# A change to a kernel

A Trainium2 kernel in raw Bass. Each change is traced through the code before it is run; then its result is given, and at the end why.

## The inputs

From the reference program:

~~~python
D_MODEL = 1024
BATCH = 1
SEQ = 512
DEPTH = 1
GLA_HEADS = 4
GLA_DK = 128
GLA_DV = 256
GLA_GATE_RANK = 16
GLA_GATE_NORM = 16.0
GLA_CHUNK = 64
SWA_HEADS = 16
SWA_KV_HEADS = 4
SWA_HEAD_DIM = 64
SWA_WINDOW = 128
SWA_BLOCK = 128
ROPE_THETA = 500000.0
ROPE_DIM = SWA_HEAD_DIM // 4
PEER_HEADS = 8
PEER_NKEYS = 128
PEER_EXPERTS = PEER_NKEYS * PEER_NKEYS
PEER_QDIM = 256
PEER_TOPK = 16
PEER_TOKEN_BLOCK = 128
NORM_EPS = 1e-6
GLA_KW = GLA_HEADS * GLA_DK
GLA_VW = GLA_HEADS * GLA_DV
SWA_QW = SWA_HEADS * SWA_HEAD_DIM
SWA_KVW = SWA_KV_HEADS * SWA_HEAD_DIM
IN_SPLITS = (GLA_KW, GLA_KW, GLA_VW, GLA_VW, GLA_GATE_RANK, SWA_QW, SWA_KVW, SWA_KVW, D_MODEL, D_MODEL)
IN_WIDTH = sum(IN_SPLITS)
IN_SPLIT_POINTS = tuple(int(v) for v in np.cumsum(IN_SPLITS)[:-1])
N_HEADS_A = 8
HEAD_DIM_A = 64
ROPE_DIM_A = HEAD_DIM_A // 4
NOPE_DIM_A = HEAD_DIM_A - ROPE_DIM_A
KV_RANK = 128
IDX_HEADS = 8
IDX_DIM = 32
IDX_ROPE_DIM = IDX_DIM // 4
TOPK_MAX = 256
N_HEADS_B = 8
def setup_inputs(seed=0):
    out = dict(first_inputs(seed))
    for name, value in second_inputs(seed + 1).items():
        if name != "x":
            out[name + "_2"] = value
    return out
def setup_inputs(seed=0):
    import zlib
    import numpy as np
    out = dict(_drawn_inputs(seed))
    spreads = {}
    factors = {'norm_mix_g': 3.385,
     'b_gk': 3.519,
     'gla_norm_g': 6.246,
     'q_norm_g': 8.0,
     'k_norm_g': 8.0,
     'attn_sinks': 64.0,
     'norm_ffn_g': 8.0,
     'w_peer_q': 3.375,
     'peer_sub_keys': 3.372,
     'peer_u': 3.667,
     'peer_v': 3.343,
     'g_mix_2': 3.458,
     'g_kv_2': 28.946,
     'g_out_a_2': 64.0,
     'g_out_b_2': 64.0,
     'g_ffn_2': 37.198}
    for name, (base, spread) in spreads.items():
        noise = np.random.default_rng([zlib.crc32(name.encode()), seed]).standard_normal(out[name].shape)
        drawn = base * np.exp(spread * noise) if base else spread * noise
        out[name] = jnp.asarray(drawn.astype(out[name].dtype))
    for name, factor in factors.items():
        out[name] = (out[name] * factor).astype(out[name].dtype)
    return out
~~~

## The kernel

This version passes the check below. Parts that the changes do not touch are left out, as marked.

~~~python
from contextlib import ExitStack
import numpy as np
import concourse.bass as bass
from concourse import mybir
F32 = mybir.dt.float32
F32R = mybir.dt.float32r
I32 = mybir.dt.int32
U32 = mybir.dt.uint32
ALU = mybir.AluOpType
ACT = mybir.ActivationFunctionType
AX = mybir.AxisListType
T, D = 512, 1024
NB = T // 128
NC = D // 128
EPS = 1e-6
NEG = -1e30
GONE = -3e38
# ... lines 18 to 21 left out
UNIT = 2048
def const_table():
    p = np.arange(128)
    cols, at = [], {}
    def add(name, a):
        a = np.asarray(a, np.float32).reshape(128, -1)
        at[name] = (sum(c.shape[1] for c in cols), a.shape[1])
# ... lines 29 to 31 left out
    same = (p[:, None] // 64) == (p[None, :] // 64)
# ... lines 33 to 37 left out
    add("causal", np.concatenate([np.zeros((128, 384)), np.where(p[None, :] <= p[:, None], 0, NEG)], 1))
    inv = (np.float32(THETA) ** (-np.arange(0, 16, 2, dtype=np.float32) / np.float32(16))).astype(np.float32)
    ang = np.arange(T, dtype=np.float32)[:, None] * inv[None, :]
    add("cos1", np.cos(ang).astype(np.float32).reshape(NB, 128, 8).transpose(1, 0, 2))
    add("sin1", np.sin(ang).astype(np.float32).reshape(NB, 128, 8).transpose(1, 0, 2))
    inv8 = (np.float32(THETA) ** (-np.arange(0, 8, 2, dtype=np.float32) / np.float32(8))).astype(np.float32)
# ... lines 44 to 50 stand in the diff
    return np.concatenate(cols, 1), at
class Tok:
    def __init__(self, sem=None, value=None):
        self.sem, self.value, self.used = sem, value, False
class Queue:
    def __init__(self, sem):
        self.sem, self.items, self.last, self.pending = sem, [], None, []
    def __call__(self, emit, *waits, chain=True):
        waits = [w for w in flat(waits) if w is not None]
        if chain and self.last is not None:
            waits.append(self.last)
# ... lines 62 to 65 left out
        tok = Tok(self.sem)
        self.items.append((emit, waits, tok))
        self.last = tok
        return tok
    def number(self):
        n = 0
        for _, _, tok in self.items:
            if tok.sem is self.sem and tok.used:
                n += 1
                tok.value = n
    def play(self, eng):
        seen = {}
        for emit, waits, tok in self.items:
            need = {}
            for w in waits:
                k = id(w.sem)
                if w.value > need.get(k, (None, 0))[1]:
                    need[k] = (w.sem, w.value)
# ... lines 84 to 88 left out
            if tok.sem is not self.sem:
                ins.then_inc(tok.sem, 16)
            elif tok.used:
                ins.then_inc(self.sem, 1)
def flat(x):
    for y in x:
        if isinstance(y, (list, tuple)):
# ... lines 96 to 102 stand in the diff
        ncst = sum(n for _, n in at.values())
        cst = ctx.enter_context(nc.sbuf_tensor("cst", [128, ncst], F32))
        Xt = ctx.enter_context(nc.sbuf_tensor("xres", [128, NB * D], F32))
        Hh = ctx.enter_context(nc.sbuf_tensor("ht_hi", [128, NC * T], F32R))
        Hl = ctx.enter_context(nc.sbuf_tensor("ht_lo", [128, NC * T], F32R))
        ring = ctx.enter_context(nc.sbuf_tensor("ring", [128, R * UNIT], F32))
        parts = ctx.enter_context(nc.sbuf_tensor("parts", [128, 2 * 2 * UNIT], F32R))
        SCR = 26632
        with nc.sbuf_tensor("scr_parts", [128, SCR], F32R) as scr_r:
            pass
        scr = ctx.enter_context(nc.sbuf_tensor("scr", [128, SCR], F32))
        PSt = ctx.enter_context(nc.psum_tensor("ps", [128, 8 * 512], F32))
        P = Queue(sem("s_pe"))
        A = Queue(sem("s_act"))
        V = Queue(sem("s_dve"))
        G = Queue(sem("s_pool"))
        S = Queue(sem("s_sp"))
        engines = [P, A, V, G]
        def c(name):
            o, n = at[name]
            return cst[:, o:o + n]
        X = Xt[:, :].rearrange("p (b d) -> p b d", b=NB)
        HTh = Hh[:, :].rearrange("p (c t) -> p c t", c=NC)
        HTl = Hl[:, :].rearrange("p (c t) -> p c t", c=NC)
        ident = c("ident")
        one = c("one")
        dma_count = {}
        def dma(s, dst, src, *waits):
            dma_count[id(s)] = dma_count.get(id(s), 0) + 16
            tok = Tok(s, dma_count[id(s)])
            waits = [w for w in flat(waits) if w is not None]
            for w in waits:
                w.used = True
            S.items.append((lambda e: e.dma_start(dst, src), waits, tok))
            return tok
        def barrier(*more):
            toks = [e.last for e in engines if e.last is not None] + [m for m in flat(more)]
            for e in engines:
                e.pending = e.pending + toks
            return toks
        def at_(o, n):
            assert o + n <= SCR
            return scr[:, o:o + n]
# ... lines 146 to 148 left out
        bank_free = [[] for _ in range(8)]
        bank_at = [0]
        held = set()
        def bank():
            while bank_at[0] % 8 in held:
                bank_at[0] += 1
            b = bank_at[0] % 8
            bank_at[0] += 1
            free = bank_free[b]
            bank_free[b] = []
            return b, PSt[:, b * 512:(b + 1) * 512], free
        slot_sem = [sem(f"s_slot{i}") for i in range(R)]
        slot_free = [[] for _ in range(R)]
        slot_open = [True] * R
        part_free = [[] for _ in range(2)]
# ... lines 164 to 169 left out
        def plan_cols(w, a, count, n=256, raw=False):
            for k in range(count):
                planned(NC * n, wcols(w, a + n * k, n), raw=raw)
        def load(m):
            i = m % R
            view = ring[:, i * UNIT:(i + 1) * UNIT]
            toks = [dma(slot_sem[i], dst(view), src, slot_free[i] if k == 0 else [])
# ... lines 177 to 179 left out
        def split(m):
            n, _, raw = plan[m]
            i, view, tl = loaded[m]
# ... lines 183 to 188 left out
            lo = parts[:, (2 * k + 1) * UNIT:(2 * k + 1) * UNIT + n]
# ... lines 190 to 223 left out
        def take_cols(n=256):
            k, (hi, lo), t = take()
            return k, (cview(hi, n), cview(lo, n)), t
        def evac_parts(hi, lo, src, *waits):
            t1 = A(lambda e: e.activation(hi, src, ACT.Copy), *waits, chain=False)
            t2 = V(lambda e: e.tensor_tensor(lo, src, hi.bitcast(F32), ALU.subtract), *waits, t1, chain=False)
# ... lines 230 to 234 left out
        s_x = [sem(f"s_x{b}") for b in range(NB)]
        def load_x(*waits):
            return [dma(s_x[b], X[:, b, :], inp["x"][0, b * 128:(b + 1) * 128, :], waits) for b in range(NB)]
        t_x = load_x()
        s_cst = sem("s_cst")
        t_cst = dma(s_cst, cst[:, :], inp["cst"])
        small_n = [0]
        def small(dst, src, *waits):
            small_n[0] += 1
            return dma(sem(f"s_small{small_n[0]}"), dst, src, *waits)
        def bcast(dst, row, *waits):
            return small(dst, row.partition_broadcast(128), *waits)
        P.pending += [t_cst]
        evac_i = [0]
        def evac(dst, src, *waits):
            evac_i[0] += 1
            if evac_i[0] % 2:
                return A(lambda e: e.activation(dst, src, ACT.Copy), *waits, chain=False)
            return V(lambda e: e.tensor_copy(dst, src), *waits, chain=False)
# ... lines 254 to 257 left out
        def transposes(src, dst, n, *waits, parted=False):
            toks = []
            for j0 in range(0, n, 4):
                k = min(4, n - j0)
                b, ps, free = bank()
                for j in range(j0, j0 + k):
                    t = P(lambda e, j=j, j0=j0, ps=ps: e.transpose(
                        ps[:, (j - j0) * 128:(j - j0 + 1) * 128], src(j), ident),
                        waits, free if j == j0 else [], chain=False)
                pv = ps[:, 0:k * 128].rearrange("p (k t) -> p k t", k=k)
                t = evac_parts(*dst(j0, k), pv, t) if parted else [evac(dst(j0, k), pv, t)]
                bank_free[b] = t
                toks += t
            return toks
        def matmuls(ps, pairs, *waits):
            n = len(pairs)
            for i, (l, r) in enumerate(pairs):
                t = P(lambda e, i=i, l=l, r=r: e.matmul(ps, l, r, start=(i == 0), stop=(i == n - 1)),
                      waits if i == 0 else [], chain=False)
            return t
        def norm_T(gain, shift, o, rows, t_gain, meanwhile=None):
# ... lines 279 to 318 left out
        def cols_major(wv, n0, th, tw):
            b, ps, free = bank()
            t = matmuls(ps, [x for cc in range(NC) for x in three(
                wv[0][:, cc, n0:n0 + 128], wv[1][:, cc, n0:n0 + 128], HTh[:, cc, :], HTl[:, cc, :])], th, tw, free)
            return b, ps, t
        def rows_major(wv, n, blk, th, tw):
            b, ps, free = bank()
            tk = slice(blk * 128, (blk + 1) * 128)
            t = matmuls(ps[:, 0:n], [x for cc in range(NC) for x in three(
                HTh[:, cc, tk], HTl[:, cc, tk], wv[0][:, cc, 0:n], wv[1][:, cc, 0:n])], th, tw, free)
            return b, ps, t
        def cview(v, n):
            return v[:, 0:NC * n].rearrange("p (c n) -> p c n", c=NC)
        def bc(ap, shape):
            return ap.broadcast_to(shape)
        def softmax_T(SS, H, L, PT, mrow, nrow, den, sink, es, logits, pt_free, fill):
            t_e, done = [], []
            def weights(g):
                hs = slice(4 * g, 4 * g + 4)
                t = V(lambda e: e.tensor_reduce(mrow[:, hs], SS[:, hs, :], AX.X, ALU.max), logits(g))
                if sink is not None:
                    t = V(lambda e: e.tensor_tensor(mrow[:, hs], mrow[:, hs], sink[:, hs], ALU.max))
                    V(lambda e: e.tensor_tensor(es[:, hs], sink[:, hs], mrow[:, hs], ALU.subtract))
                t = V(lambda e: e.tensor_scalar(nrow[:, hs], mrow[:, hs], -1.0, None, ALU.mult))
                for h in range(4 * g, 4 * g + 4):
                    t2 = A(lambda e, h=h: e.activation(SS[:, h, :], SS[:, h, :], ACT.Exp, bias=nrow[:, h:h + 1],
                                                       accum_out=den[:, h:h + 1]), t, chain=False)
                if sink is not None:
                    t2 = A(lambda e: e.activation(es[:, hs], es[:, hs], ACT.Exp), t)
                t_e.append(t2)
# ... lines 349 to 355 left out
            def turned(g, t):
                for kt in range(L // 128):
                    b, ps, free = bank()
                    for j in range(4):
                        t2 = P(lambda e, j=j, kt=kt, ps=ps: e.transpose(
                            ps[:, j * 128:(j + 1) * 128], SS[:, 4 * g + j, kt * 128:(kt + 1) * 128], ident), t,
                            free if j == 0 else [], chain=False)
                    bank_free[b] = [A(lambda e, kt=kt, ps=ps: e.activation(
                        PT[:, kt, 4 * g:4 * g + 4, :], ps.rearrange("p (k t) -> p k t", k=4), ACT.Copy), t2, pt_free,
                        chain=False)]
                    done.extend(bank_free[b])
# ... lines 367 to 399 left out
        w1, w2 = inp["w_in"], inp["w_in_2"]
# ... lines 401 to 431 left out
        def row(name):
            return inp[name] if len(inp[name].shape) == 1 else inp[name].rearrange("o d -> (o d)")
        t_g = bcast(at_(0, D), row("norm_mix_g"))
        def gla():
# ... lines 436 to 444 left out
            KE = at_(20480, 2048).rearrange("p (b n) -> p b n", b=NB)
# ... lines 446 to 589 left out
        th, OAT, bar, turn_a = gla()
# ... lines 591 to 629 left out
            def fill():
                next(rest, None)
# ... lines 632 to 690 left out
                def logits(g, n=n, L=L, SSv=SSv, k0=k0, before=before):
                    h0 = 4 * g
                    for par in range(2):
                        b, ps, free = bank()
                        for m in range(2):
                            h = h0 + par + 2 * m
                            t = matmuls(ps[:, m * L:(m + 1) * L],
                                        [(QT2[par * 64:par * 64 + 64, h // 2, n * 128:(n + 1) * 128],
                                          KT2[par * 64:par * 64 + 64, h // 4, k0:k0 + L])], free if m == 0 else [])
                        t = V(lambda e, ps=ps, h0=h0, par=par, L=L, SSv=SSv: e.scalar_tensor_tensor(
                            out=SSv[:, h0 + par:h0 + par + 3:2, :], in0=ps[:, 0:2 * L].rearrange("p (m k) -> p m k", m=2),
                            scalar=0.125, in1=bc(band[:, 256 - L:256].unsqueeze(1), [128, 2, L]),
                            op0=ALU.mult, op1=ALU.add), t, before, chain=False)
                        bank_free[b] = [t]
                    return t
# ... lines 706 to 726 left out
        def join(w1, th, MA, OBT):
            GT = at_(0, 4096).rearrange("p (c t) -> p c t", c=NC)
            MT = at_(4096, 4096).rearrange("p (c t) -> p c t", c=NC)
# ... lines 730 to 765 left out
        rows = join(w1, th, MA, OBT)
# ... lines 767 to 825 left out
        def peer(gain, shift, gate_row, rows, t_gain, keys, nq, aside, later):
# ... lines 827 to 861 left out
            OH = [parts_at(8192 + 2048 * r, 2048).rearrange("p (s q n) -> p s q n", s=4, q=4) for r in range(4)]
            HS = [at_(16384 + 512 * r, 512).rearrange("p (m q i) -> p m q i", m=2, q=2) for r in range(4)]
# ... lines 864 to 909 left out
            def top16(n, src, work, vals, idx, cost, *waits):
                for g in range(n):
                    V(lambda e, g=g: e.max(vals[:, g, 0:8], src[:, g, :]), waits if g == 0 else [], chain=(g == 0))
# ... lines 913 to 926 left out
            def choose():
                t_sc = [scores(tb) for tb in range(NB)]
                turned = None
                for tb in range(NB):
# ... lines 931 to 959 left out
                    for r, src in enumerate((IX[0], IX[1], GA.rearrange("p h k -> p (h k)"))):
                        turned = P(lambda e, r=r, src=src, ps=ps: e.transpose(ps[:, r * 128:(r + 1) * 128], src, ident),
# ... lines 962 to 968 left out
            def spread():
# ... lines 970 to 983 left out
                for u in range(17):
                    for k in range(8):
# ... lines 986 to 1003 left out
                        for m in range(2):
                            b, ps, free = bank()
                            pv = ps.rearrange("p (q s i) -> p q s i", q=2, s=2)
                            for q in range(2):
                                t2 = matmuls(pv[:, q, :, :], [(OH[r][:, 0, 2 * m + q, :], OH[r][:, 2:4, 2 * m + q, :])],
# ... lines 1009 to 1012 left out
                            t3 = A(lambda e, r=r, m=m, pv=pv: e.activation(HS[r][:, m, :, :], pv[:, :, 1, :], ACT.Copy),
# ... lines 1014 to 1042 left out
            while at_u < 2 * NU:
                if at_u == 2 * NU - 6:
                    for _ in aside:
                        pass
                    bar = [P.last, A.last, V.last, G.last, t_ms]
# ... lines 1048 to 1078 left out
            def down(u):
                i, (vh, vl), tw = take()
                vh, vl = [x.rearrange("p (j n) -> p j n", j=2) for x in (vh, vl)]
                for blk in range(NB):
                    for s in range(2):
                        b = 2 * blk + s
                        tk, sl = slice(blk * 128, (blk + 1) * 128), slice(s * 512, (s + 1) * 512)
                        pairs = [x for j in range(2) for x in three(
# ... lines 1087 to 1103 left out
            rows = [[] for _ in range(NB)]
            for blk in range(NB):
                for s in range(2):
                    b = 2 * blk + s
                    ps = PSt[:, b * 512:(b + 1) * 512]
                    xv = X[:, blk, s * 512:(s + 1) * 512]
# ... lines 1110 to 1119 left out
            return rows, after
        def keys1():
            i, v, tw = take()
            return i, (lambda j: v[:, j * 128:(j + 1) * 128]), tw
        def modulation1():
# ... lines 1125 to 1161 stand in the diff
            t_z = G(lambda e: e.memset(WUK, 0.0))
            t_z2 = G(lambda e: e.memset(KRP, 0.0))
            uk = inp["w_uk_2"].rearrange("(j r) n k -> r n j k", r=2)
            t_wuk = [small(WUK[r * 64 + 16:r * 64 + 64], uk[r], t_z) for r in range(2)]
            V(lambda e: e.tensor_copy(PF, POS), t_pos)
# ... lines 1167 to 1186 left out
            def rows_to(dst, n, toks):
                i, (hi, lo), tw = take()
                for blk in range(NB):
                    b, ps, t = rows_major((cview(hi, n), cview(lo, n)), n, blk, th, tw)
                    t = evac(dst[:, blk, :], ps[:, 0:n], t)
                    bank_free[b] = [t]
                    toks.append(t)
                part_free[i] = [P.last]
            rows_to(M2[:, :, 0:256], 256, t_m2)
            rows_to(M2[:, :, 256:448], 192, t_m2)
# ... lines 1197 to 1203 stand in the diff
                t_lat = V(lambda e, blk=blk: e.scalar_tensor_tensor(
                    out=LATN[:, blk, :], in0=M2[:, blk, 0:128], scalar=ssl[:, blk:blk + 1], in1=gkv, op0=ALU.mult,
                    op1=ALU.mult), t, t_gkv, chain=False)
            QAh = QA.rearrange("p b (h d) -> p b h d", h=8)
            IQh = M2[:, :, 144:400].rearrange("p b (h d) -> p b h d", h=8)
# ... lines 1209 to 1213 left out
            t_riq = rope(IQh[:, :, :, 0:4], IQh[:, :, :, 4:8], bc(ci.unsqueeze(2), [128, 4, 8, 4]),
                         bc(si.unsqueeze(2), [128, 4, 8, 4]), tmp4(128, "p (b h j) -> p b h j", b=4, h=8))
            rope(M2[:, :, 128:136], M2[:, :, 136:144], ca, sa, tmp4(32, "p (b j) -> p b j", b=4))
            rope(M2[:, :, 400:404], M2[:, :, 404:408], ci, si, tmp4(16, "p (b j) -> p b j", b=4))
            for r in range(2):
                V(lambda e, r=r: e.tensor_copy(KRP[:, :, 64 * r:64 * r + 16], M2[:, :, 128:144]), t_z2)
            for r in range(4):
                V(lambda e, r=r: e.tensor_copy(IKP[:, :, r, :], M2[:, :, 400:432]), chain=False)
# ... lines 1222 to 1387 stand in the diff
            for blk in range(NB):
                for s in range(2):
                    t = A(lambda e, blk=blk, s=s: e.activation(TB[:, 0, :], MIX[:, blk, 512 * s:512 * s + 512], ACT.Square,
                                                               accum_out=ssm[:, 2 * blk + s:2 * blk + s + 1]))
            t = rstd_of(ssm, 512, t)
            for blk in range(NB):
                for s in range(2):
                    mv = MIX[:, blk, 512 * s:512 * s + 512]
                    t_mx = V(lambda e, blk=blk, s=s, mv=mv: e.scalar_tensor_tensor(
                        out=mv, in0=mv, scalar=ssm[:, 2 * blk + s:2 * blk + s + 1], in1=go[:, 512 * s:512 * s + 512],
                        op0=ALU.mult, op1=ALU.mult), t, t_go, chain=False)
                t_mt = transposes(lambda j, blk=blk: MIX[:, blk, j * 128:(j + 1) * 128],
                                  lambda j0, k, blk=blk: MT[:, j0:j0 + k, blk * 128:(blk + 1) * 128], NC, t_mx)
            t_mt = [A.last, V.last]
            after = modulated(1, 8320, 10368, "g_ffn_2", bar, t_ms)
            rows = {}
            for s in range(4):
                i, v, tw = take()
                w = cview(v, 256)
                for blk in range(NB):
                    b, ps, free = bank()
                    t = matmuls(ps[:, 0:256], [(MT[:, cc, blk * 128:(blk + 1) * 128], w[:, cc, :]) for cc in range(NC)],
                                t_mt, tw, free)
# ... lines 1411 to 1417 stand in the diff
            return rows, after
        rows, (sh2, gs2, t_mod) = mixed(MIX, ga1, bar)
        def keys2():
            kd = at_(8192, 256)
            t = G(lambda e: e.memset(kd, 0.0))
# ... lines 1423 to 1426 left out
        rows, t_gf = peer(gs2, sh2, mod_d[5 * D:6 * D], rows, t_mod, keys2, 8, iter(()), final_gain)
# ... lines 1428 to 1432 left out
        for b in range(NB):
            t_n = V(lambda e, b=b: e.scalar_tensor_tensor(out=X[:, b, :], in0=X[:, b, :], scalar=ssf[:, b:b + 1], in1=gf,
                                                          op0=ALU.mult, op1=ALU.mult), t, t_gf, chain=False)
            finish.append(dma(sem(f"s_out{b}"), out[0, b * 128:(b + 1) * 128, :], X[:, b, :], t_n))
# ... lines 1437 to 1442 left out
        def _(e):
            S.play(e)
            for w in finish:
                e.wait_ge(w.sem, w.value)
        @block.scalar
        def _(e):
            A.play(e)
        @block.vector
        def _(e):
            V.play(e)
        @block.tensor
        def _(e):
            P.play(e)
        @block.gpsimd
        def _(e):
            G.play(e)
def _arrays(inputs):
    a = {k: np.asarray(v) for k, v in inputs.items()}
    table, at = const_table()
# ... lines 1462 to 1481 left out
         "g_out_a_2", "g_out_b_2", "w_out_2", "g_ffn_2", "w_peer_q_2", "peer_keys1_2", "peer_keys2_2", "peer_u_2",
         "peer_v_2", "g_final_2"]
def make(nc, sent, at, dbg=None):
    inp = {k: nc.dram_tensor(f"in_{k}", v.shape, mybir.dt.from_np(v.dtype), kind="ExternalInput").ap()
           for k, v in sent.items()}
# ... lines 1487 to 1494 stand in the diff
    sent, at = _arrays(inputs)
    nc = _bacc.Bacc("TRN2", target_bir_lowering=False, num_devices=1)
    make(nc, sent, at)
    r = _run(nc, [{f"in_{k}": v for k, v in sent.items()}], core_ids=[0])
    return r.results[0]["out_x"]
~~~

## The check

Each version is built for the chip and then run in the instruction-level simulator with its race detector on. The run must end, and the outputs must be finite and agree with the reference within bounds. A version can fail by a data race, a semaphore race, a deadlock, NaN or inf, wrong values, a read of memory that it has not written, or a refusal by the build. The simulator fills memory that was never written with NaN and refuses most reads of bytes that still belong to an earlier tile.

## Change 1, to the kernel above

~~~diff
--- before.py
+++ after.py
@@ -44,7 +44,7 @@
     add("inv", np.broadcast_to(np.concatenate([inv, inv8]), (128, 12)))
     r = p[:, None] % 64
     add("selA", np.concatenate([np.where(r < 8, 8.0, 0.0), np.where((r >= 8) & (r < 16), 8.0, 0.0)], 1))
-    h = np.arange(8)[None, :]
+    h = 2 * np.arange(4)[None, :] + p[:, None] // 64
     add("selBm", r == 8 + h)
     add("selBa", r == h)
     add("one", np.ones((128, 1)))
@@ -96,7 +96,7 @@
             yield from flat(y)
         else:
             yield y
-def build(nc, inp, out, at, gbuf, hbuf, mod_d, dbg=None):
+def build(nc, inp, out, at, gbuf, hbuf, xbuf, mod_d, dbg=None):
     with ExitStack() as ctx:
         def sem(name):
             return ctx.enter_context(nc.semaphore(name))
@@ -1125,37 +1125,47 @@
             return modulated(0, 4096, 6144, "g_mix_2", P.last, A.last, V.last, t_ms)
         rows, (sh1, gs1, t_mod) = peer(at_(12288, D), None, None, rows, t_gain, keys1, 16,
                                        modulation(22528, 26624, [e.last for e in engines]), modulation1)
+        s_xs = [sem(f"s_xs{b}") for b in range(NB)]
+        t_xs = [dma(s_xs[b], xbuf[b], X[:, b, :], rows[b]) for b in range(NB)]
         th = norm_T(gs1, sh1, 0, rows, t_mod)
         bar = barrier()
         ga1 = at_(SCR - 1024, D)
         t_ga1 = bcast(ga1, mod_d[2 * D:3 * D], bar, t_ms)
-        def sparse(w2, th, bar):
+        def mixers(w2, th, t_xs, bar):
             QA = at_(0, 2048).rearrange("p (b n) -> p b n", b=NB)
             KRP = at_(2048, 512).rearrange("p (b n) -> p b n", b=NB)
             IKP = at_(2560, 512).rearrange("p (b r n) -> p b r n", b=NB, r=4)
             RTMP = at_(3072, 1024)
             M2 = at_(8192, 1792).rearrange("p (b n) -> p b n", b=NB)
-            LATN = at_(9984, 512).rearrange("p (b n) -> p b n", b=NB)
-            LATT, KRT = at_(10496, 512), at_(11008, 512)
-            IQT = at_(11520, 1024).rearrange("p (j t) -> p j t", j=2)
-            IKT = at_(12544, 512)
-            QAT = at_(13056, 2048).rearrange("p (j t) -> p j t", j=4)
-            WUK = at_(15104, 512).rearrange("p (j r) -> p j r", j=4)
-            WUV = at_(15616, 512)
-            MIX = at_(16128, 4096).rearrange("p (b n) -> p b n", b=NB)
-            QL = at_(20224, 1024).rearrange("p (h t) -> p h t", h=8)
-            OL = QL
-            SCO, SCW = at_(21248, 512), at_(21760, 512)
-            RL = [at_(22928, 512), at_(23440, 512)]
-            AM = at_(23952, 512)
-            o = 24464
+            LATN = at_(10240, 512).rearrange("p (b n) -> p b n", b=NB)
+            LATT, KRT = at_(10752, 512), at_(11264, 512)
+            IQT = at_(11776, 1024).rearrange("p (j t) -> p j t", j=2)
+            IKT = at_(12800, 512)
+            QAT = at_(13312, 2048).rearrange("p (j t) -> p j t", j=4)
+            WUK = at_(15360, 512).rearrange("p (j r) -> p j r", j=4)
+            WUV = at_(15872, 512)
+            MIX = at_(16384, 4096).rearrange("p (b n) -> p b n", b=NB)
+            VB = MIX[:, :, 512:1024]
+            SCO = [None, at_(4096, 256), at_(4352, 384), at_(4736, 512)]
+            SCW = at_(5248, 512)
+            RL = [at_(5760, 512), at_(6272, 512)]
+            LF = at_(6784, 512).rearrange("p (b n) -> p b n", b=NB)
+            QL = [at_(20480 + 512 * k, 512).rearrange("p (h t) -> p h t", h=4) for k in range(2)]
+            B16 = at_(21504, 2048).rearrange("p (j k) -> p j k", j=4)
+            AM = [None, at_(23552, 256), at_(23808, 384), at_(24192, 512)]
+            QBT, KBT = [Xt[:, 2048 * k:2048 * k + 2048].rearrange("p (j t) -> p j t", j=4) for k in range(2)]
+            o = 24704
             gkv = at_(o, 128)
             ANG, KK, RR, RC = [at_(o + 128 + 48 * k, 48) for k in range(4)]
             SIN, COS = [at_(o + 320 + 48 * k, 48).rearrange("p (b j) -> p b j", b=NB) for k in range(2)]
             POS = at_(o + 416, 4).bitcast(I32)
             PF, ssl = at_(o + 420, 4), at_(o + 424, 4)
             IWS = at_(o + 428, 32).rearrange("p (b h) -> p b h", b=NB)
-            mrow, nrow, den, m8 = [at_(o + 460 + 8 * k, 8) for k in range(4)]
+            m8, fb = at_(o + 460, 8), at_(o + 468, 8)
+            FZ, FT = [at_(o + 476 + 32 * k, 32).rearrange("p (b h) -> p b h", b=NB) for k in range(2)]
+            mrow, nrow, den = [[at_(o + 540 + 12 * k + 4 * r, 4) for r in range(3)] for k in range(3)]
+            t_fb = bcast(fb, row("b_forget_2"), bar)
+            t_lf0 = G(lambda e: e.memset(LF, 0.0))
             t_gkv = bcast(gkv, row("g_kv_2"), bar)
             t_pos = small(POS, inp["positions_2"], bar)
             t_wuv = small(WUV, inp["w_uv_2"].rearrange("o r h d -> (o r) (h d)"), bar)
@@ -1197,7 +1207,7 @@
             for s in range(2):
                 rows_to(QA[:, :, 256 * s:256 * s + 256], 256, t_qa)
             for blk in range(NB):
-                t = A(lambda e, blk=blk: e.activation(SCO[:, 0:128], M2[:, blk, 0:128], ACT.Square,
+                t = A(lambda e, blk=blk: e.activation(SCW[:, 0:128], M2[:, blk, 0:128], ACT.Square,
                                                       accum_out=ssl[:, blk:blk + 1]), t_m2)
             t = rstd_of(ssl, 128, t)
             for blk in range(NB):
@@ -1222,166 +1232,194 @@
             t_iw = V(lambda e: e.tensor_scalar(IWS, M2[:, :, 432:440], 8.0 ** -0.5, None, ALU.mult))
             def by_block(j0, k, dst):
                 return dst.rearrange("p (b t) -> p b t", b=NB)[:, j0:j0 + k, :]
+            t_tr = []
+            for blk in range(NB):
+                t_tr += transposes(lambda j, blk=blk: M2[:, blk, 144 + j * 128:144 + (j + 1) * 128],
+                                   lambda j0, k, blk=blk: IQT[:, j0:j0 + k, blk * 128:(blk + 1) * 128], 2, t_riq)
+            t_tr += transposes(lambda j: IKP[:, j, :, :].rearrange("p r n -> p (r n)"),
+                               lambda j0, k: by_block(j0, k, IKT), 4, t_iw)
             for blk in range(NB):
                 transposes(lambda j, blk=blk: QA[:, blk, j * 128:(j + 1) * 128],
                            lambda j0, k, blk=blk: QAT[:, j0:j0 + k, blk * 128:(blk + 1) * 128], 4, t_rqa)
-                transposes(lambda j, blk=blk: M2[:, blk, 144 + j * 128:144 + (j + 1) * 128],
-                           lambda j0, k, blk=blk: IQT[:, j0:j0 + k, blk * 128:(blk + 1) * 128], 2, t_riq)
             transposes(lambda j: LATN[:, j, :], lambda j0, k: by_block(j0, k, LATT), 4, t_lat)
             transposes(lambda j: KRP[:, j, :], lambda j0, k: by_block(j0, k, KRT), 4, t_iw)
-            transposes(lambda j: IKP[:, j, :, :].rearrange("p r n -> p (r n)"), lambda j0, k: by_block(j0, k, IKT), 4, t_iw)
-            barrier(t_wuk, t_wuv)
-            def fill():
-                pass
-            before, pt_free = None, None
-            for n in range(NB):
-                L = 128 * (n + 1)
-                SS = at_(0, 8 * L).rearrange("p (h k) -> p h k", h=8)
-                PT = at_(4096, 8 * L).rearrange("p (k h q) -> p k h q", h=8, q=128)
-                tok = slice(n * 128, n * 128 + 128)
-                t_ql = []
-                for par in range(2):
-                    b, ps, free = bank()
-                    for m in range(4):
-                        t = matmuls(ps[:, m * 128:(m + 1) * 128],
-                                    [(WUK[par * 64:par * 64 + 64, m, :], QAT[par * 64:par * 64 + 64, m, tok])],
-                                    free if m == 0 else [])
-                    t = evac(QL[:, par:8:2, :], ps.rearrange("p (m q) -> p m q", m=4), t, pt_free)
-                    bank_free[b] = [t]
-                    t_ql.append(t)
-                if n == 0:
-                    am = c("causal")[:, 384:512]
-                    t_am = None
-                else:
-                    am = AM[:, 0:L]
-                    rl_free = [None, None]
-                    for h in range(8):
-                        b, ps, free = bank()
-                        lo = (h % 4) * 32
-                        t = matmuls(ps[:, 0:L], [(IQT[lo:lo + 32, h // 4, tok], IKT[lo:lo + 32, 0:L])], free)
-                        t = A(lambda e, h=h, ps=ps, L=L: e.activation(RL[h % 2][:, 0:L], ps[:, 0:L], ACT.Relu,
-                                                                      scale=32.0 ** -0.5), t, rl_free[h % 2], chain=False)
-                        bank_free[b] = [t]
-                        w = IWS[:, n, h:h + 1]
-                        if h == 0:
-                            t = V(lambda e, w=w, L=L: e.tensor_scalar(SCO[:, 0:L], RL[0][:, 0:L], w, None, ALU.mult), t)
-                        else:
-                            t = V(lambda e, w=w, h=h, L=L: e.scalar_tensor_tensor(
-                                out=SCO[:, 0:L], in0=RL[h % 2][:, 0:L], scalar=w, in1=SCO[:, 0:L], op0=ALU.mult, op1=ALU.add), t)
-                        rl_free[h % 2] = t
-                    V(lambda e, tok=tok: e.tensor_tensor(SCO[:, tok], SCO[:, tok], c("causal")[:, 384:512], ALU.add))
-                    for k in range(16):
-                        src = SCO if k == 0 else SCW
-                        V(lambda e, src=src, L=L: e.max(m8, src[:, 0:L]))
-                        V(lambda e, src=src, L=L: e.match_replace(SCW[:, 0:L], m8, src[:, 0:L], GONE))
-                    t_am = V(lambda e, L=L: e.tensor_scalar(AM[:, 0:L], SCW[:, 0:L], -2e38, NEG, ALU.is_gt, ALU.mult))
-                def logits(g, n=n, L=L, SS=SS, am=am, t_am=t_am, before=before, tok=tok, t_ql=t_ql):
-                    for h in range(4 * g, 4 * g + 4):
-                        lo = (h % 2) * 64
-                        b, ps, free = bank()
-                        t = matmuls(ps[:, 0:L], [(QL[:, h, :], LATT[:, 0:L]),
-                                                 (QAT[lo:lo + 64, h // 2, tok], KRT[lo:lo + 64, 0:L])], t_ql, free)
-                        t = V(lambda e, h=h, ps=ps, L=L, SS=SS, am=am: e.scalar_tensor_tensor(
-                            out=SS[:, h, :], in0=ps[:, 0:L], scalar=0.125, in1=am, op0=ALU.mult, op1=ALU.add),
-                            t, t_am, before, chain=False)
-                        bank_free[b] = [t]
-                    return t
-                t_pt, before = softmax_T(SS, 8, L, PT, mrow, nrow, den, None, None, logits, pt_free, fill)
-                t_ol = []
-                for hh in range(2):
-                    b, ps, free = bank()
-                    t = matmuls(ps.rearrange("p (h q) -> p h q", h=4),
-                                [(LATN[:, kt, :], PT[:, kt, 4 * hh:4 * hh + 4, :]) for kt in range(n + 1)], t_pt, free)
-                    t = evac(OL[:, 4 * hh:4 * hh + 4, :], ps.rearrange("p (h q) -> p h q", h=4), t)
-                    bank_free[b] = [t]
-                    t_ol.append(t)
-                b, ps, free = bank()
-                for h in range(8):
-                    t = matmuls(ps[:, h * 64:(h + 1) * 64], [(OL[:, h, :], WUV[:, h * 64:(h + 1) * 64])], t_ol, free)
-                t = evac(MIX[:, n, 0:512], ps, t)
-                bank_free[b] = [t]
-                pt_free = P.last
-            bar = barrier()
-            return M2, MIX, bar
-        M2, MIX, bar = sparse(w2, th, bar)
-        def forgetting(w2, th, M2, MIX, bar):
-            QBT, KBT = [at_(9984 + 2048 * k, 2048).rearrange("p (j t) -> p j t", j=4) for k in range(2)]
-            VB = at_(14080, 2048).rearrange("p (b n) -> p b n", b=NB)
-            B16 = at_(20224, 4096).rearrange("p (h k) -> p h k", h=8)
-            A16 = at_(24320, 512)
-            o = 24832
-            FZ, FT = at_(o, 32).rearrange("p (b h) -> p b h", b=NB), at_(o + 32, 32).rearrange("p (b h) -> p b h", b=NB)
-            fb, mrow, nrow, den = [at_(o + 64 + 8 * k, 8) for k in range(4)]
-            LF = at_(4096, 512).rearrange("p (b n) -> p b n", b=NB)
-            t_fb = bcast(fb, row("b_forget_2"), bar)
-            t_lf0 = G(lambda e: e.memset(LF, 0.0))
             V(lambda e: e.tensor_tensor(FZ, M2[:, :, 440:448], bc(fb.unsqueeze(1), [128, NB, 8]), ALU.add), t_fb)
             log_sigmoid(FZ, FT, LF[:, :, 0:8], V.last, t_lf0)
             V(lambda e: e.tensor_scalar(LF[:, :, 8:16], LF[:, :, 0:8], -1.0, None, ALU.mult))
             t_lf = V(lambda e: e.tensor_copy(LF[:, :, 64:80], LF[:, :, 0:16]))
+            rl_free = [None, None]
+            for n in range(1, NB):
+                L = 128 * (n + 1)
+                tok = slice(n * 128, n * 128 + 128)
+                for h in range(8):
+                    b, ps, free = bank()
+                    lo = (h % 4) * 32
+                    t = matmuls(ps[:, 0:L], [(IQT[lo:lo + 32, h // 4, tok], IKT[lo:lo + 32, 0:L])], t_tr, free)
+                    t = A(lambda e, h=h, ps=ps, L=L: e.activation(RL[h % 2][:, 0:L], ps[:, 0:L], ACT.Relu,
+                                                                  scale=32.0 ** -0.5), t, rl_free[h % 2], chain=False)
+                    bank_free[b] = [t]
+                    w = IWS[:, n, h:h + 1]
+                    if h == 0:
+                        t = V(lambda e, w=w, n=n, L=L: e.tensor_scalar(SCO[n], RL[0][:, 0:L], w, None, ALU.mult), t)
+                    else:
+                        t = V(lambda e, w=w, h=h, n=n, L=L: e.scalar_tensor_tensor(
+                            out=SCO[n], in0=RL[h % 2][:, 0:L], scalar=w, in1=SCO[n], op0=ALU.mult, op1=ALU.add), t)
+                    rl_free[h % 2] = t
+                V(lambda e, n=n, tok=tok: e.tensor_tensor(SCO[n][:, tok], SCO[n][:, tok], c("causal")[:, 384:512], ALU.add))
+            def choose():
+                for n in range(1, NB):
+                    L = 128 * (n + 1)
+                    for k in range(16):
+                        src = SCO[n] if k == 0 else SCW[:, 0:L]
+                        V(lambda e, src=src: e.max(m8, src))
+                        V(lambda e, src=src, L=L: e.match_replace(SCW[:, 0:L], m8, src, GONE))
+                        yield
+                    V(lambda e, n=n, L=L: e.tensor_scalar(AM[n], SCW[:, 0:L], -2e38, NEG, ALU.is_gt, ALU.mult))
+            choice = choose()
+            def best(k):
+                for _ in range(k):
+                    next(choice, None)
+            def kept(dst, src, *waits):
+                return A(lambda e: e.activation(dst, src, ACT.Copy), *waits, chain=False)
+            for dst in (QBT, KBT):
+                for s in range(2):
+                    i, v, tw = take_cols()
+                    best(8)
+                    for j in range(2):
+                        b, ps, t = cols_major(v, j * 128, th, tw)
+                        bank_free[b] = [kept(dst[:, 2 * s + j, :], ps, t, t_xs)]
+                    part_free[i] = [P.last]
+            for s in range(2):
+                i, v, tw = take_cols()
+                best(8)
+                for blk in range(NB):
+                    b, ps, t = rows_major(v, 256, blk, th, tw)
+                    bank_free[b] = [kept(VB[:, blk, 256 * s:256 * s + 256], ps[:, 0:256], t)]
+                part_free[i] = [P.last]
             b, ps, free = bank()
             for sb in range(NB):
                 t = P(lambda e, sb=sb, ps=ps: e.matmul(ps[:, sb * 128:512], LF[:, sb, :], c("uo")[:, 0:512 - sb * 128],
                                                       start=(sb == 0), stop=(sb == NB - 1), skip_group_check=True),
                       t_lf, free, chain=False)
+            best(49)
+            A16 = IQT[:, 0, :]
             V(lambda e, ps=ps: e.tensor_scalar(A16, ps, c("selA")[:, 0:1], c("selA")[:, 1:2], ALU.mult, ALU.add), t)
-            for h in range(8):
-                t_ab = V(lambda e, ps=ps, h=h: e.tensor_scalar(B16[:, h, :], ps, c("selBm")[:, h:h + 1], c("selBa")[:, h:h + 1],
-                                                               ALU.mult, ALU.add), chain=False)
+            for j in range(4):
+                t_ab = V(lambda e, ps=ps, j=j: e.tensor_scalar(B16[:, j, :], ps, c("selBm")[:, j:j + 1],
+                                                               c("selBa")[:, j:j + 1], ALU.mult, ALU.add), chain=False)
             bank_free[b] = [t_ab]
-            t_qk = []
-            for k, dst in enumerate((QBT, KBT)):
-                for s in range(2):
-                    i, v, tw = take_cols()
-                    for j in range(2):
-                        b, ps, t = cols_major(v, j * 128, th, tw)
-                        t = evac(dst[:, 2 * s + j, :], ps, t)
-                        bank_free[b] = [t]
-                        t_qk.append(t)
-                    part_free[i] = [P.last]
-            t_vb = []
-            for s in range(2):
-                i, v, tw = take_cols()
-                for blk in range(NB):
-                    b, ps, t = rows_major(v, 256, blk, th, tw)
-                    t = evac(VB[:, blk, 256 * s:256 * s + 256], ps[:, 0:256], t)
-                    bank_free[b] = [t]
-                    t_vb.append(t)
-                part_free[i] = [P.last]
-            def fill():
-                pass
-            before, pt_free = None, None
-            for n in range(NB):
+            barrier(t_wuk, t_wuv)
+            SSs = [at_(0, 2048), at_(2048, 2048), at_(8192, 2048)]
+            PTs = [at_(4096, 2048), at_(6144, 2048)]
+            OL = [at_(12288 + 512 * k, 512).rearrange("p (h t) -> p h t", h=4) for k in range(2)]
+            steps = [(True, n, g) for n in range(NB) for g in range(2)]
+            steps += [(False, n, g) for n in reversed(range(NB)) for g in range(2)]
+            ss_free, pt_free, ql_free, ol_free = [None] * 3, [None] * 2, [None] * 2, [None] * 2
+            t_ql, t_e, t_pt, t_ol = {}, {}, {}, {}
+            def view(i):
+                _, n, g = steps[i]
                 L = 128 * (n + 1)
-                SS = at_(0, 8 * L).rearrange("p (h k) -> p h k", h=8)
-                PT = at_(4096, 8 * L).rearrange("p (k h q) -> p k h q", h=8, q=128)
+                return (n, g, L, SSs[i % 3][:, 0:4 * L].rearrange("p (h k) -> p h k", h=4),
+                        PTs[i % 2][:, 0:4 * L].rearrange("p (k h q) -> p k h q", h=4, q=128))
+            def latent(i):
+                n, g, L, SS, PT = view(i)
+                b, ps, free = bank()
+                for hh in range(4):
+                    m, lo = (4 * g + hh) // 2, hh % 2 * 64
+                    t = matmuls(ps[:, hh * 128:(hh + 1) * 128],
+                                [(WUK[lo:lo + 64, m, :], QAT[lo:lo + 64, m, n * 128:(n + 1) * 128])],
+                                free if hh == 0 else [])
+                t_ql[i] = evac(QL[i % 2], ps.rearrange("p (h q) -> p h q", h=4), t, ql_free[i % 2])
+                bank_free[b] = [t_ql[i]]
+            def weights(i):
+                n, g, L, SS, PT = view(i)
                 tok = slice(n * 128, n * 128 + 128)
-                def logits(g, n=n, L=L, SS=SS, before=before, tok=tok):
-                    for h in range(4 * g, 4 * g + 4):
-                        lo = (h % 2) * 64
-                        b, ps, free = bank()
-                        t = matmuls(ps[:, 0:L], [(QBT[lo:lo + 64, h // 2, tok], KBT[lo:lo + 64, h // 2, 0:L]),
-                                                 (A16[lo:lo + 64, tok], B16[lo:lo + 64, h, 0:L])], t_qk, t_ab, free)
-                        t = V(lambda e, h=h, ps=ps, L=L, SS=SS: e.scalar_tensor_tensor(
-                            out=SS[:, h, :], in0=ps[:, 0:L], scalar=0.125, in1=c("causal")[:, 512 - L:512], op0=ALU.mult,
-                            op1=ALU.add), t, before, chain=False)
-                        bank_free[b] = [t]
-                    return t
-                t_pt, before = softmax_T(SS, 8, L, PT, mrow, nrow, den, None, None, logits, pt_free, fill)
+                r = i % 3
+                for hh in range(4):
+                    h = 4 * g + hh
+                    lo = (h % 2) * 64
+                    b, ps, free = bank()
+                    if steps[i][0]:
+                        pairs = [(QL[i % 2][:, hh, :], LATT[:, 0:L]), (QAT[lo:lo + 64, h // 2, tok], KRT[lo:lo + 64, 0:L])]
+                        mask = AM[n] if n else c("causal")[:, 384:512]
+                        t = t_ql[i]
+                    else:
+                        pairs = [(QBT[lo:lo + 64, h // 2, tok], KBT[lo:lo + 64, h // 2, 0:L]),
+                                 (A16[lo:lo + 64, tok], B16[lo:lo + 64, h // 2, 0:L])]
+                        mask = c("causal")[:, 512 - L:512]
+                        t = None
+                    t = matmuls(ps[:, 0:L], pairs, t, free)
+                    t2 = V(lambda e, hh=hh, ps=ps, mask=mask: e.scalar_tensor_tensor(
+                        out=SS[:, hh, :], in0=ps[:, 0:L], scalar=0.125, in1=mask, op0=ALU.mult, op1=ALU.add),
+                        t, ss_free[r], chain=False)
+                    bank_free[b] = [t2]
+                if steps[i][0]:
+                    ql_free[i % 2] = t
+                V(lambda e: e.tensor_reduce(mrow[r], SS, AX.X, ALU.max))
+                t = V(lambda e: e.tensor_scalar(nrow[r], mrow[r], -1.0, None, ALU.mult))
+                for hh in range(4):
+                    t_e[i] = A(lambda e, hh=hh: e.activation(SS[:, hh, :], SS[:, hh, :], ACT.Exp, bias=nrow[r][:, hh:hh + 1],
+                                                             accum_out=den[r][:, hh:hh + 1]), t, chain=False)
+            def turned(i):
+                n, g, L, SS, PT = view(i)
+                r = i % 3
+                V(lambda e: e.reciprocal(den[r], den[r]), t_e[i])
+                t = V(lambda e: e.tensor_tensor(SS, SS, bc(den[r].unsqueeze(2), [128, 4, L]), ALU.mult))
+                t_pt[i] = []
+                for kt in range(n + 1):
+                    b, ps, free = bank()
+                    for hh in range(4):
+                        t2 = P(lambda e, hh=hh, kt=kt, ps=ps: e.transpose(
+                            ps[:, hh * 128:(hh + 1) * 128], SS[:, hh, kt * 128:(kt + 1) * 128], ident), t,
+                            free if hh == 0 else [], chain=False)
+                    t3 = kept(PT[:, kt, :, :], ps.rearrange("p (h q) -> p h q", h=4), t2, pt_free[i % 2])
+                    bank_free[b] = [t3]
+                    t_pt[i].append(t3)
+                ss_free[r] = t2
+            def values(i):
+                n, g, L, SS, PT = view(i)
                 b, ps, free = bank()
-                for h in range(8):
-                    t = matmuls(ps[:, h * 64:(h + 1) * 64],
-                                [(PT[:, kt, h, :], VB[:, kt, h * 64:(h + 1) * 64]) for kt in range(n + 1)],
-                                t_pt, t_vb, free)
-                t = evac(MIX[:, n, 512:1024], ps, t)
-                bank_free[b] = [t]
-                pt_free = P.last
-            bar = barrier()
-            return bar
-        bar = forgetting(w2, th, M2, MIX, bar)
+                if steps[i][0]:
+                    t = matmuls(ps.rearrange("p (h q) -> p h q", h=4),
+                                [(LATN[:, kt, :], PT[:, kt, :, :]) for kt in range(n + 1)], t_pt[i], free)
+                    t_ol[i] = evac(OL[i % 2], ps.rearrange("p (h q) -> p h q", h=4), t, ol_free[i % 2])
+                    bank_free[b] = [t_ol[i]]
+                else:
+                    for hh in range(4):
+                        h = 4 * g + hh
+                        t = matmuls(ps[:, hh * 64:(hh + 1) * 64],
+                                    [(PT[:, kt, hh, :], VB[:, kt, h * 64:(h + 1) * 64]) for kt in range(n + 1)],
+                                    t_pt[i], free if hh == 0 else [])
+                    bank_free[b] = [evac(MIX[:, n, 512 + 256 * g:768 + 256 * g], ps[:, 0:256], t)]
+                pt_free[i % 2] = t
+            def widened(i):
+                n, g, L, SS, PT = view(i)
+                b, ps, free = bank()
+                for hh in range(4):
+                    h = 4 * g + hh
+                    t = matmuls(ps[:, hh * 64:(hh + 1) * 64], [(OL[i % 2][:, hh, :], WUV[:, h * 64:(h + 1) * 64])],
+                                t_ol[i], free if hh == 0 else [])
+                ol_free[i % 2] = t
+                bank_free[b] = [evac(MIX[:, n, 256 * g:256 * g + 256], ps[:, 0:256], t)]
+            latent(0)
+            count = len(steps)
+            for i in range(count + 3):
+                if i < count:
+                    weights(i)
+                if i + 1 < count and steps[i + 1][0]:
+                    latent(i + 1)
+                if 0 <= i - 3 and steps[i - 3][0]:
+                    widened(i - 3)
+                if 0 <= i - 2 < count:
+                    values(i - 2)
+                if 0 <= i - 1 < count:
+                    turned(i - 1)
+            return MIX, barrier()
+        MIX, bar = mixers(w2, th, t_xs, bar)
         def mixed(MIX, ga1, bar):
-            go = at_(20224, D)
-            ssm = at_(21248, 8)
+            go = at_(21504, D)
+            ssm = at_(22528, 8)
+            t_x = [dma(s_x[b], X[:, b, :], xbuf[b], bar) for b in range(NB)]
             MT = at_(0, 4096).rearrange("p (c t) -> p c t", c=NC)
             TB = at_(4096, 1024).rearrange("p (k n) -> p k n", k=2)
             t_go = [bcast(go[:, 0:512], row("g_out_a_2"), bar), bcast(go[:, 512:1024], row("g_out_b_2"), bar)]
@@ -1411,7 +1449,7 @@
                     xv = X[:, blk, s * 256:(s + 1) * 256]
                     m = blk % 2
                     t = V(lambda e, ps=ps, s=s, m=m: e.tensor_tensor(TB[:, m, 0:256], ps[:, 0:256], ga1[:, s * 256:(s + 1) * 256], ALU.mult), t, t_ga1)
-                    V(lambda e, xv=xv, m=m: e.tensor_tensor(xv, xv, TB[:, m, 0:256], ALU.add))
+                    V(lambda e, xv=xv, m=m: e.tensor_tensor(xv, xv, TB[:, m, 0:256], ALU.add), t_x[blk])
                     bank_free[b] = [t]
                     rows[blk] = [V.last]
                 release(i, P.last)
@@ -1487,8 +1525,9 @@
     out = nc.dram_tensor("out_x", (1, T, D), F32, kind="ExternalOutput").ap()
     gbuf = nc.dram_tensor("gbuf", (32, 128, 16, 128), F32, kind="Internal").ap()
     hbuf = nc.dram_tensor("hbuf", (32, 128, 2048), F32, kind="Internal").ap()
+    xbuf = nc.dram_tensor("xbuf", (NB, 128, D), F32, kind="Internal").ap()
     mod_d = nc.dram_tensor("mod_d", (6 * D,), F32, kind="Internal").ap()
-    build(nc, inp, out, at, gbuf, hbuf, mod_d, dbg)
+    build(nc, inp, out, at, gbuf, hbuf, xbuf, mod_d, dbg)
 def kernel(**inputs):
     import concourse.bacc as _bacc
     from concourse.bass_utils import run_bass_kernel_spmd as _run
~~~

### Trace

1. The diff in order.
 - Table: `selBm`/`selBa` go from 8 columns to 4, with `h = 2j + p // 64`.
 - `build`/`make`: new DRAM tensor `xbuf` of (4, 128, 1024).
 - After the first `peer`: four semaphores `s_xs{b}` and DMAs X → `xbuf`.
 - `mixers` merges `sparse` and `forgetting`. The scratch map is new, QBT/KBT live in `Xt`, and VB lives in `MIX[:, :, 512:1024]`.
 - The rms dump moves to `SCW[:, 0:128]`.
 - Transposes are reordered and `t_tr` is added. Scoring for n = 1..3 moves ahead, and the top-k becomes the generator `choose`.
 - Projections are copied out by `kept` on ScalarE. B16 becomes [4, 512], and A16 is `IQT[:, 0, :]`.
 - A 16-step pipeline: `latent`, `weights`, `turned`, `values`, `widened`.
 - `mixed`: `go`/`ssm` move, X is reloaded on `s_x`, and the residual add waits on `t_x[blk]`.

2. Selectors. `r` is (128,1) and `h` is (128,4), so both tables are (128,4). At p = 64+9, j = 0: h = 1, r = 9 = 8+h, so selBm is 1. The reader takes `B16[lo:lo + 64, h // 2, 0:L]` with lo = (h%2)*64. Head 1 gives lo = 64, j = 0. The column matches its head.

3. Scratch map. M2 8192–9984, LATN 10240–10752, LATT to 11264, KRT to 11776, IQT to 12800, IKT to 13312, QAT to 15360, WUK to 15872, WUV to 16384, MIX to 20480, QL to 21504, B16 to 23552, AM to 24704. Small items end at 24704+576 = 25280, below `ga1` at 25608. SCO/SCW/RL/LF cover 4096–7296. After the second barrier the SS buffers take 0–4096 and 8192–10240, ending exactly at LATN. PT takes 4096–8192, and OL takes 12288–13312 (second half of IQT, plus IKT). A16 at 11776–12288 is untouched. No live pair overlaps.

4. Is X saved before QBT/KBT replace it? `kept(dst[:, 2 * s + j, :], ps, t, t_xs)` waits on all four saves. The `norm_T` reads precede `bar = barrier()`, whose tokens ScalarE's next instruction carries. The reload `dma(s_x[b], X[:, b, :], xbuf[b], bar)` waits on the last token of every engine. ScalarE had waited for `t_xs`, so the `xbuf` write precedes its read. `s_x[b]` goes 32 → 48, with the earlier DMAs long complete. The add `V(... xv, xv ..., t_x[blk])` waits for 48. Closed.

5. Does the choice finish before AM is used? Each n yields 16 times, 48 in total. Six `best(8)` calls make 48 `next` calls, and the 17th writes AM[1] before starting n = 2. `best(49)` then resumes past the last yield and writes AM[3]. VectorE's chain orders `m8`, SCW and AM. The barrier precedes every PT write over SCO.

6. A16 overwrites IQT's first half. Its VectorE write waits on `t`, the last LF matmul, which follows every index matmul on TensorE. Matmuls complete in program order, as the Trainium skill's TensorE page states. LF's zeros come from GpSimd and reach `log_sigmoid` through `t_lf0`; its body is left out, but the call is unchanged. `t_fb` gates the FZ add. The M2 read is ordered through rstd, which follows `t_m2`. The dropped `t_qk`/`t_vb`/`t_ab` waits are replaced by the last tokens inside `barrier(t_wuk, t_wuv)`.

7. Pipeline slots, i = 0, 5 and 15.
 - `weights(5)` writes SS 2. `ss_free[2]` came from `turned(2)` at iteration 3.
 - `turned(5)` at iteration 6 writes PT 1. `pt_free[1]` came from `values(3)` at iteration 5.
 - `latent(5)` at iteration 4 writes QL 1. `ql_free[1]` came from `weights(3)`.
 - `values(5)` at iteration 7 writes OL 1. `ol_free[1]` came from `widened(3)` at iteration 6.
 - nrow/den rotate by 3. `turned(2)` waited on `t_e[2]`, and the exps of step 5 wait on a later VectorE token.
 - Step 15: `turned` at 16, `values` at 17. Iteration 18 reaches `steps[15][0]`, which is False. Indices stay in range, and each wait names an earlier token, so there is no cycle.

8. VB shares bytes with its output. Forgetting steps run n = 3 down to 0. Step (3,0) reads VB columns 0–255 of kt 0–3, then writes block 3, columns 0–255. Step (3,1) uses columns 256–511, and n = 2 reads only kt 0–2. The output copy waits for the last matmul. Closed.

9. PSUM in `latent`. The removed code opened one bank per parity:
 `[(WUK[par * 64:par * 64 + 64, m, :], QAT[par * 64:par * 64 + 64, m, tok])]`,
 so four matmuls of a bank shared one row tile. The new code opens one bank for four heads with `m, lo = (4 * g + hh) // 2, hh % 2 * 64`. At i = 0, in bank b: hh 0 has K rows 0–63 and columns 0–127; hh 1 has rows 64–127 and columns 128–255; hh 2 has rows 0–63; hh 3 has rows 64–127. Each writes 128 partitions, all four quadrants of the same bank.

10. Does anything separate hh 0 from hh 1? `matmuls` issues with `chain=False`, and the wait list is `free if hh == 0 else []`, so hh 1..3 carry no semaphore wait. Pending barrier tokens only gate the first. The Trainium skill's TensorE page says matmuls in distinct row groups run concurrently, starting about 4 ns apart, while completing in order. Its PSUM page says different row tiles cannot access one bank at the same time, that software must synchronise them, and that two such writes into one bank × quadrant raise the collision error from 4 fp32 columns per matmul. These write 128 columns. Disjoint columns do not help, since the bank is the unit. Completion order does not keep the writes apart.

11. Do other new matmul groups do this? `weights` sparse: a K = 128 matmul, then a K = 64 one. The first occupies all rows, so these are not disjoint row tiles. `weights` forgetting: both pairs use the same `lo`, one bank per head. `values`, `widened` and the transposes use K = 128. The printed sliding-window `logits` opens a bank per `par`. Only `latent` mixes tiles (0,·) and (64,·) in one bank, in all eight sparse steps.

12. Operands. ScalarE and VectorE read PSUM and write SBUF in fp32. GpSimd only memsets SBUF. B16's VectorE op has one PSUM input and two [P,1] scalars. Legal.

13. Weighing. The X aliasing, VB aliasing and slot rotation close. What stays open is the unordered pair of row tiles in one PSUM bank in `latent(0)`, met at the first pipeline step on every schedule, since no wait separates them. The forecast is a PSUM bank conflict. The doubt is whether the detector tracks row tiles within TensorE; without that the version would likely pass.

Verdict before the run: it fails with a data race (chance of passing: 36 in 100).

### Result

The version failed with a data race.

~~~text
PsumBankConflict: PSUM bank conflict (core 0): PE WRITE(ps) and the earlier PE WRITE(ps) both use PSUM bank 7, partitions 0-31, and nothing orders them: the earlier instruction is PE instruction #10737 and engine PE is only synchronized with PE instructions through #10736. PSUM collision: two Tensor Engine matmuls from different row tiles (stationary operands at SBUF partitions 0 and 64, tiling mode 64x128) write the same PSUM bank quadrant (partitions 0-127 and 0-127) without ordering. The PE array runs different row tiles of one tiling mode concurrently; on trn2 this is NRT error 1004 (PSUM_COLLISION) at 4 or more fp32 columns per matmul and silently wrong sums at 1-2 columns.
Prior Instruction I-25279 :  PE Matmult wait:S[s_small16]>=16 out=[dt.float32@ps_set+3584:[[4096, 128], [1, 128]]] in=[dt.float32@scr_set+13312:[[26632, 64], [1, 128]], dt.float32@scr_set+15360:[[26632, 64], [1, 128]]] start_tensor_calc=True stop_tensor_calc=True tile_size=(64, 128) tile_position=(0, 0) 
Current Instruction I-25280 :  PE Matmult out=[dt.float32@ps_set+3712:[[4096, 128], [1, 128]]] in=[dt.float32@scr_set+1717760:[[26632, 64], [1, 128]], dt.float32@scr_set+1719808:[[26632, 64], [1, 128]]] start_tensor_calc=True stop_tensor_calc=True tile_size=(64, 128) tile_position=(64, 0) 
~~~

## Trying a fix

Steps 9 and 10 found it: #10737 is `hh` 0 of `latent(0)` at `ps` 3584, the current instruction `hh` 1 at 3712, both in bank 7, with tile positions (0, 0) and (64, 0). The repair must give each `lo` its own bank.

~~~diff
--- before.py
+++ after.py
@@ -1324,12 +1324,17 @@
             def latent(i):
                 n, g, L, SS, PT = view(i)
-                b, ps, free = bank()
-                for hh in range(4):
-                    m, lo = (4 * g + hh) // 2, hh % 2 * 64
-                    t = matmuls(ps[:, hh * 128:(hh + 1) * 128],
-                                [(WUK[lo:lo + 64, m, :], QAT[lo:lo + 64, m, n * 128:(n + 1) * 128])],
-                                free if hh == 0 else [])
-                t_ql[i] = evac(QL[i % 2], ps.rearrange("p (h q) -> p h q", h=4), t, ql_free[i % 2])
-                bank_free[b] = [t_ql[i]]
+                t_ql[i] = []
+                for par in range(2):
+                    b, ps, free = bank()
+                    lo = par * 64
+                    for k in range(2):
+                        m = 2 * g + k
+                        t = matmuls(ps[:, k * 128:(k + 1) * 128],
+                                    [(WUK[lo:lo + 64, m, :], QAT[lo:lo + 64, m, n * 128:(n + 1) * 128])],
+                                    free if k == 0 else [])
+                    t = evac(QL[i % 2][:, par:4:2, :], ps[:, 0:256].rearrange("p (h q) -> p h q", h=2), t,
+                             ql_free[i % 2])
+                    bank_free[b] = [t]
+                    t_ql[i].append(t)
             def weights(i):
                 n, g, L, SS, PT = view(i)
~~~

Each bank in `latent` now sees one row tile, and its next user waits for the copy through `bank_free`. Head `4 * g + 2 * k + par` lands in QL slot `2 * k + par`, as before. `weights` flattens the list `t_ql[i]`, and both copies wait on `ql_free`. One more bank per call shifts the rotation and the ScalarE/VectorE alternation, but every wait still names an earlier token. SBUF does not grow. A fault hidden behind this first pipeline step remains the main doubt. Chance of passing: 85 in 100.

The patched version passed the check.

The run confirms that a bank per `lo` ends the conflict and that the longer bank rotation and changed ScalarE/VectorE alternation bring no new fault; the patched version was not run on a chip. It is a cure: no wait was added between the row tiles. A bank for each `lo` is not the only repair, though the try says "must": a wait between the matmuls of the two row tiles would order their writes as well. It gives up the one bank and single copy for four heads in `latent`, now two of each. The rest of the change stays, and the printed code shows no other place to mend.

## Why change 1 failed

The rule that decides the case comes from the Trainium skill's PSUM page: different row tiles of one tiling mode may not write one bank × quadrant unordered, even at disjoint columns. A chip is harmed too, since that page measured error 1004 from 4 fp32 columns per matmul, and these write 128. Before the change the removed `sparse` was protected by opening one bank per `par`.

The trace in hindsight. Steps 9 and 10 decided it and hold. The result settles step 13's doubt whether the detector tracks row tiles within TensorE: it does. Step 11's clearance of the other groups is borne out in the simulator by the patched version. Step 6 rested partly on left-out lines, the bodies of `log_sigmoid` and `rstd_of`; the patched version shows no fault there.

To carry over. When matmuls whose operands span only part of the 128 partitions are regrouped to share a PSUM bank, check that any two of one tiling mode that write a common quadrant of it come from the same row tile or are ordered by a wait or an explicit drain; disjoint columns do not keep different row tiles apart.
